# A change to a kernel

A Trainium2 kernel in raw Bass. Each change is traced through the code before it is run; then its result is given, and at the end why.

## The inputs

From the reference program:

~~~python
D_MODEL = 1024
BATCH = 1
SEQ = 256
DEPTH = 2
MLA_HEADS = 16
MLA_Q_RANK = 384
MLA_KV_RANK = 256
MLA_NOPE = 64
MLA_ROPE = 32
MLA_QK = MLA_NOPE + MLA_ROPE
MLA_V = 64
ROPE_THETA = 10000.0
Q_BLOCK = 128
GLA_HEADS = 4
GLA_DK = D_MODEL // 2 // GLA_HEADS
GLA_DV = D_MODEL // GLA_HEADS
GLA_GATE_RANK = 16
GLA_TAU = 16.0
GLA_CHUNK = 64
PEER_HEADS = 8
PEER_NKEYS = 128
PEER_EXPERTS = PEER_NKEYS * PEER_NKEYS
PEER_QDIM = 128
PEER_HALF = PEER_QDIM // 2
PEER_TOPK = 16
PEER_BLOCK = 128
NORM_EPS = 1e-6
N_MLA = (DEPTH + 1) // 2
N_GLA = DEPTH // 2
DEPTH_2 = 1
HEAD_DIM = 64
GRID_W = 64
NA_HEADS = 8
NA_KH_MAX = 8
NA_KW = 16
NA_QCB = NA_KW
NA_SPAN = 2 * NA_KW
SW_HEADS = 8
SW_KV_HEADS = 2
SW_WINDOW = 128
SW_BLOCK = 128
T5_BUCKETS = 32
T5_MAX_DIST = 128
FFN_HIDDEN = -(-8 * D_MODEL // (3 * 256)) * 256
A_W = NA_HEADS * HEAD_DIM
B_QW = SW_HEADS * HEAD_DIM
B_KVW = SW_KV_HEADS * HEAD_DIM
IN_WIDTHS = [A_W, A_W, A_W, B_QW, B_KVW, B_KVW, D_MODEL, D_MODEL]
def setup_inputs(seed=0):
    out = dict(first_inputs(seed))
    for name, value in second_inputs(seed + 1).items():
        if name != "x":
            out[name + "_2"] = value
    return out
def setup_inputs(seed=0):
    import zlib
    import numpy as np
    out = dict(_drawn_inputs(seed))
    spreads = {}
    factors = {'mla_g_q_lat': 4.129,
     'mla_g_kv_lat': 3.557,
     'mla_g_qn': 4.443,
     'mla_g_kn': 4.407,
     'gla_b_g': 7.463,
     'gla_g_on': 4.278,
     'norm_mix_2': 5.561,
     'q_norm_a_2': 8.0,
     'k_norm_a_2': 8.0,
     'rpb_a_2': 6.506,
     'q_norm_b_2': 8.0,
     'k_norm_b_2': 8.0,
     'sink_b_2': 8.0,
     't5_table_2': 8.0,
     'norm_ffn_2': 8.0}
    for name, (base, spread) in spreads.items():
        noise = np.random.default_rng([zlib.crc32(name.encode()), seed]).standard_normal(out[name].shape)
        drawn = base * np.exp(spread * noise) if base else spread * noise
        out[name] = __import__('jax').numpy.asarray(drawn.astype(out[name].dtype))
    for name, factor in factors.items():
        out[name] = (out[name] * factor).astype(out[name].dtype)
    return out
~~~

## The kernel

This version passes the check below. Parts that the changes do not touch are left out, as marked.

~~~python
import math
from contextlib import ExitStack
import numpy as np
import concourse.bass as bass
from concourse import mybir
ALU = mybir.AluOpType
ACT = mybir.ActivationFunctionType
# ... lines 8 to 13 stand in the diff
D = 1024
KD = D // P
T = 256
NT = T // P
EPS = 1e-6
# ... lines 19 to 21 left out
R_Q, R_KV = 384, 256
W_DOWN = R_Q + R_KV + ROPE
H_G, DK_G, DV_G, R_G, TAU, CH = 4, 128, 256, 16, 16.0, 64
NCH = T // CH
G_Q, G_K, G_V, G_R, G_LOW = 0, 512, 1024, 2048, 3072
# ... lines 27 to 32 stand in the diff
W_IN2 = 4352
FFN = 2816
NFT = FFN // P
NEG = -1e30
COLS = {}
# ... lines 38 to 52 left out
        self.sem, self.base = sem, 0
    def at(self, n):
        return n + self.base
# ... lines 56 to 59 left out
        self.sem, self.count = sem, 0
# ... lines 61 to 66 left out
class Kernel:
    def __init__(self, nc, ctx, dram):
        self.nc, self.ctx, self.dram = nc, ctx, dram
        self.signals, self.named = {}, {}
        self.bank = [ctx.enter_context(nc.psum_tensor(f"bank{i}", [P, 512], F32)) for i in range(8)]
# ... lines 72 to 91 left out
    def sb(self, ctx, name, shape, dt=F32):
        self.named[name] = self.named.get(name, 0) + 1
        return ctx.enter_context(self.nc.sbuf_tensor(f"{name}_{self.named[name]}", shape, dt))
    def sig(self, name):
        if name not in self.signals:
            self.signals[name] = Signal(self.ctx.enter_context(self.nc.semaphore(name)))
        return self.signals[name]
# ... lines 99 to 162 left out
def split_hi(k, act, n):
# ... lines 164 to 169 left out
    act.activation(k.hi[:, n % RING, 0:x * e], k.raw[:, n % RAW, 0:x * e], ACT.Copy).then_inc(k.hi_done, 1)
def split_lo(k, eng, n):
# ... lines 172 to 175 left out
    eng.tensor_tensor(k.lo[:, n % RING, 0:x * e], k.raw[:, n % RAW, 0:x * e],
                      k.hi[:, n % RING, 0:x * e].bitcast(F32), ALU.subtract).then_inc(k.lo_at[n][0], 1)
class Norm:
    def __init__(self, k, gain, base):
        self.k, self.gain, self.banks = k, k.col(gain), k.bank[base:base + 4]
        self.squared, self.summed, self.rooted, self.spread, self.turned, self.hi, self.lo = (
            k.sig(f"no_{x}") for x in ("squared", "summed", "rooted", "spread", "turned", "hi", "lo"))
# ... lines 183 to 186 left out
    def roots(self, pool):
        k = self.k
        pool.wait_ge(self.squared.sem, self.squared.at(1))
        pool.wait_ge(self.summed.sem, self.summed.at(1))
        k.pool_chain.link(pool, pool.tensor_scalar(k.mean[:], k.mean[:], EPS, None, ALU.add))
        pool.tensor_tensor(k.rstd[:], k.mean[:], k.minus_half[:, 0:NT], ALU.pow).then_inc(self.rooted.sem, 1)
    def diagonals(self, dve):
        k = self.k
        dve.tensor_tensor_reduce(
            out=k.xl[:, 0:4].rearrange("p c t -> p (c t)"), in0=k.h[:, 1], in1=k.h[:, 1], scale=1.0 / D, scalar=0.0,
            op0=ALU.mult, op1=ALU.add, accum_out=k.mean[:, 1:2]).then_inc(self.summed.sem, 1)
# ... lines 198 to 200 left out
        last.then_inc(self.spread.sem, 1)
    def turn(self, pe, c0, c1):
        k = self.k
        pe.wait_ge(self.spread.sem, self.spread.at(1))
        for c in range(c0, c1):
# ... lines 206 to 210 left out
            last.then_inc(self.turned.sem, 1)
    def high(self, act):
        k = self.k
        for c in range(KD):
            act.wait_ge(self.turned.sem, self.turned.at(c + 1))
# ... lines 216 to 249 left out
def transposes(k, jobs):
    turned, act_out, dve_out = k.sig("tr_turned"), k.sig("tr_act_out"), k.sig("tr_dve_out")
# ... lines 252 to 254 left out
    with k.nc.Block() as block:
        @block.scalar
        def _(act):
            for n, (_, act_copy, _) in enumerate(jobs):
                if act_copy:
                    act.wait_ge(turned.sem, turned.at(n + 1))
                    act_copy(act, k.bank[n % nb]).then_inc(act_out.sem, 1)
        @block.vector
        def _(dve):
            for n, (_, act_copy, dve_copy) in enumerate(jobs):
                if dve_copy:
                    dve.wait_ge(turned.sem, turned.at(n + 1))
# ... lines 267 to 270 left out
        def _(pe):
            for n, (blocks, _, _) in enumerate(jobs):
# ... lines 273 to 277 left out
                last.then_inc(turned.sem, 1)
# ... lines 279 to 285 left out
        def act_copy(act, bank, c=c):
            return act.activation(xh[:, c, :], bank[:, 0:T], ACT.Copy, scale=gain[:, c:c + 1])
        def dve_copy(dve, bank, c=c):
# ... lines 289 to 292 left out
def norm_groups(k, groups):
    sq, rs, ln = k.sig("nm_squared"), k.sig("nm_summed"), k.sig("nm_rstd")
    with k.nc.Block() as block:
        @block.scalar
        def _(act):
# ... lines 298 to 303 left out
            for _, _, _, _, sums in groups:
                act.activation(sums, sums, ACT.Exp, scale=-0.5).then_inc(ln.sem, 1)
        @block.vector
        def _(dve):
            for n, (_, _, _, work, sums) in enumerate(groups):
                dve.wait_ge(sq.sem, sq.at(n + 1))
                dve.tensor_reduce(sums, work, AX_X, ALU.add).then_inc(rs.sem, 1)
# ... lines 311 to 320 left out
def norm_split(k, gain):
    rooted = k.sig("ns_rooted")
    with ExitStack() as ctx:
        y = k.sb(ctx, "ns_y", [P, NT, D])
        s = k.sb(ctx, "ns_s", [P, NT])
        with k.nc.Block() as block:
            @block.scalar
            def _(act):
# ... lines 329 to 331 left out
                act.activation(s[:], s[:], ACT.Exp, scale=-0.5).then_inc(rooted.sem, 1)
# ... lines 333 to 340 left out
def gemm(k, xh, xl, kt, w, n_out, width, out, add=False):
# ... lines 342 to 350 left out
    with ExitStack() as ctx:
# ... lines 352 to 354 left out
        def chunked(eng, body, after=None):
# ... lines 356 to 364 left out
        with k.nc.Block() as block:
# ... lines 366 to 380 left out
            def _(act):
                def evacuate(c, like):
                    if not add:
                        act.wait_ge(used.sem, used.at((c + 1) * kt))
                        act.activation(out[:, 0, bass.ds(c * width, width)], k.bank[2 * (like % 2)][:, 0:width],
                                       ACT.Copy).then_inc(act_freed.sem, 1)
                def body(c, like):
                    for u in range(kt):
# ... lines 389 to 393 left out
                        act.activation(wh[:, slot, :], raw[:, (like * per + u // blk) % ring, u % blk, :],
                                       ACT.Copy).then_inc(hi.sem, 1)
# ... lines 396 to 399 left out
            def _(dve):
# ... lines 401 to 410 left out
                def body(c, like):
                    for u in range(kt):
                        n, slot = c * kt + u, (like * kt + u) % 2
                        dve.wait_ge(hi.sem, hi.at(n + 1))
                        dve.tensor_tensor(wl[:, slot, :], raw[:, (like * per + u // blk) % ring, u % blk, :],
                                          wh[:, slot, :].bitcast(F32), ALU.subtract).then_inc(lo.sem, 1)
# ... lines 417 to 447 left out
def attention(k, heads, q_of, k_of, v_of, bias_of, scale, oh, ol, sink=None):
    scored, masked, powered, scaled = k.sig("at_scored"), k.sig("at_masked"), k.sig("at_powered"), k.sig("at_scaled")
    turned, copied, valued = k.sig("at_turned"), k.sig("at_copied"), k.sig("at_valued")
    high, low = k.sig("at_high"), k.sig("at_low")
    R = 3
    S, PT, O = k.bank[0:3], k.bank[3:5], k.bank[5:7]
    with ExitStack() as ctx:
# ... lines 455 to 463 left out
        with k.nc.Block() as block:
            @block.tensor
            def _(pe):
                def scores(h):
# ... lines 468 to 472 left out
                    last.then_inc(scored.sem, 1)
# ... lines 474 to 483 left out
                for h in range(heads):
# ... lines 485 to 493 left out
                    last.then_inc(turned.sem, 1)
# ... lines 495 to 498 left out
            def _(dve):
                def link(ins):
                    k.dve_chain.link(dve, ins)
                def mask(h):
                    r = h % R
                    s = s_sb[:, r]
                    dve.wait_ge(scored.sem, scored.at(h + 1))
                    if h >= R:
                        dve.wait_ge(powered.sem, powered.at(h - R + 1))
# ... lines 508 to 513 left out
                    dve.tensor_scalar(npeak[:, r], peak[:, r], -1.0, None, ALU.mult).then_inc(masked.sem, 1)
                def normalise(h):
                    r = h % R
                    dve.wait_ge(powered.sem, powered.at(h + 1))
# ... lines 518 to 537 left out
            def _(act):
                def power(h):
                    r = h % R
                    act.wait_ge(masked.sem, masked.at(h + 1))
                    if h >= R:
                        act.wait_ge(turned.sem, turned.at(h - R + 1))
# ... lines 544 to 548 left out
                    last.then_inc(powered.sem, 1)
                def high_part(c):
                    act.wait_ge(valued.sem, valued.at(2 * c + 2))
                    act.activation(oh[:, c, :], O[c % 2][:, 0:T], ACT.Copy).then_inc(high.sem, 1)
                power(0)
                power(1)
                for h in range(heads):
                    act.wait_ge(turned.sem, turned.at(h + 1))
# ... lines 557 to 659 left out
def head_norm_rope(k, down, kv, q, kk, cs):
# ... lines 661 to 672 left out
    with ExitStack() as ctx:
# ... lines 674 to 680 left out
        def rope(eng, chain, x, t):
            for a in range(NT):
                x1, x2 = x[:, a, :, NOPE:NOPE + HALF], x[:, a, :, NOPE + HALF:QK]
                sin, cos = (cs[:, a, s].unsqueeze(1).broadcast_to([P, H_MLA, HALF]) for s in range(2))
                for n, (f, g) in enumerate(((x1, cos), (x2, sin), (x2, cos), (x1, sin))):
                    last = eng.tensor_tensor(t[:, n], f, g, ALU.mult)
                chain.link(eng, last)
                eng.tensor_tensor(x1, t[:, 0], t[:, 1], ALU.subtract)
# ... lines 689 to 694 left out
            def _(pool):
                rope(pool, k.pool_chain, kk, t[:, 1])
GROUP = 4
GROUPS = T // GROUP
Q_SLABS = 8
# ... lines 700 to 705 stand in the diff
    def take(self, n, dt=F32):
        part = self.flat[:, self.at:self.at + n]
        self.at += n
        return part if dt is F32 else part.bitcast(dt)
def peer(k, l, s0):
# ... lines 711 to 726 stand in the diff
        spare = Carver(hidden[:, NK // 2:, :].rearrange("p i t -> p (i t)"))
        qt = spare.take(H_P * T).rearrange("p (h t) -> p h t", h=H_P)
        keys = spare.take(2 * NK)
        s = spare.take(NT * H_P * 2 * NK).rearrange("p (a h c n) -> p a h c n", a=NT, h=H_P, c=2)
        top = spare.take(G * 2 * TOPK).rearrange("p (g c x) -> p g c x", g=G, c=2)
        at = spare.take(G * 2 * TOPK, U32).rearrange("p (g c x) -> p g c x", g=G, c=2)
# ... lines 733 to 740 left out
        numbers = k.bank[3][:, 0:NK]
        few = k.bank[3][:, 0:TOPK]
        atf = k.bank[6][:].rearrange("p (g c x) -> p g c x", g=G, c=2)
        def first_ps(i):
            return k.bank[i % 3][:, 0:T]
        def second_ps(a, c):
# ... lines 747 to 754 stand in the diff
            @block.sync
            def _(sp):
                if s0 == 0:
                    for n in range(AHEAD):
                        load_slab(k, sp, n)
                sp.wait_ge(zeroed.sem, zeroed.at(1))
                for c in range(2):
                    sp.dma_start(keys[c * 64:(c + 1) * 64, c * NK:(c + 1) * NK],
                                 k.dram["sub_keys"][l, :, c, :]).then_inc(keyed.sem, 16)
# ... lines 764 to 766 left out
            def _(pe):
# ... lines 768 to 788 left out
                def scores(h):
# ... lines 790 to 792 left out
                    last.then_inc(scored.sem, 1)
                def first(i):
                    r = (u0 + i) % RING
                    if i >= 3:
                        j = i - 3
                        if j > LEAD:
                            pe.wait_ge(gated.sem, gated_before(j))
                        else:
                            pe.wait_ge(bent.sem, bent.at(j + 1))
# ... lines 802 to 810 left out
                def turn_slots():
                    pe.wait_ge(ranked.sem, ranked.at(1))
                    for c in range(2):
                        for a in range(NT):
                            pe.transpose(k.bank[6][:, c * T + a * P:c * T + (a + 1) * P],
                                         expert[:, c, a * H_P:(a + 1) * H_P].rearrange("p g x -> p (g x)"), k.ident[:])
                    for a in range(NT):
                        last = pe.transpose(k.bank[7][:, a * P:(a + 1) * P],
                                            gate[:, a * H_P:(a + 1) * H_P].rearrange("p g x -> p (g x)"), k.ident[:])
# ... lines 820 to 830 stand in the diff
                    pe.wait_ge(m_lo.sem, m_lo.at(v + 1))
                    pe.wait_ge(k.hi_done, v0 + v + 1)
                    for c in range(2):
                        half = slice(c * 512, (c + 1) * 512)
                        for a in range(NT):
                            tok = slice(a * P, (a + 1) * P)
# ... lines 837 to 839 left out
                    for c in range(2):
                        half = slice(c * 512, (c + 1) * 512)
                        for a in range(NT):
                            tok = slice(a * P, (a + 1) * P)
                            last = pe.matmul(second_ps(a, c), mh[:, v % 2, tok], lo[:, r, half], start=False,
                                             stop=(v == NK - 1))
# ... lines 846 to 852 left out
                pe.wait_ge(keyed.sem, keyed.at(32))
                pe.wait_ge(q_act.sem, q_act.at(2))
                pe.wait_ge(q_dve.sem, q_dve.at(2))
# ... lines 856 to 858 left out
                pe.wait_ge(s_act.sem, s_act.at(2))
                pe.wait_ge(s_dve.sem, s_dve.at(2))
                for h in range(4, H_P):
                    scores(h)
                for i in range(2, NK):
# ... lines 864 to 871 stand in the diff
            def _(pool):
                pool.memset(keys, 0.0).then_inc(zeroed.sem, 1)
                norm.roots(pool)
                pool.iota(count[:], [[1, NK]], base=0, channel_multiplier=0).then_inc(counted.sem, 1)
                for i in range(NK):
                    split_lo(k, pool, u0 + i)
            @block.scalar
            def _(act):
                def turned_query(c):
                    act.wait_ge(k.eaten, s0 + 4 * c + 4)
                    act.activation(qt[:, 4 * c:4 * c + 2].rearrange("p h t -> p (h t)"), k.bank[4 + 2 * c][:], ACT.Copy)\
                        .then_inc(q_act.sem, 1)
                def keep_scores(h):
                    act.wait_ge(scored.sem, scored.at(h + 1))
                    act.activation(s[:, :, h].rearrange("p a c n -> p a (c n)"),
                                   k.bank[4 + h % 4][:].rearrange("p (a n) -> p a n", a=NT), ACT.Copy)\
                        .then_inc(s_act.sem, 1)
                def bend(i):
                    g = grouped(i)
                    act.wait_ge(k.eaten, u0 + i + 1)
                    ps, cut = first_ps(i), g * GROUP
                    if cut:
                        last = act.activation(ps[:, 0:cut], ps[:, 0:cut], ACT.Gelu)
                    if cut < T:
                        last = act.activation(hidden[:, i, cut:], ps[:, cut:], ACT.Gelu)
# ... lines 897 to 905 stand in the diff
                    if v > LEAD:
                        act.wait_ge(gated.sem, gated_before(v))
                    if v >= 2:
                        act.wait_ge(k.eaten, v0 + v - 1)
                    act.activation(mh[:, v % 2], hidden[:, v], ACT.Copy).then_inc(m_hi.sem, 1)
# ... lines 911 to 915 left out
                for n in range(SLABS):
# ... lines 917 to 925 left out
                        keep_scores(4)
                        keep_scores(6)
                    i = n - U0
                    if 0 <= i < NK:
                        bend(i)
# ... lines 931 to 938 stand in the diff
            def _(dve):
                def ordered(steps):
                    for ins in steps:
                        last = ins
                    k.dve_chain.link(dve, last)
                def turned_query(c):
                    dve.wait_ge(k.eaten, s0 + 4 * c + 4)
                    dve.tensor_copy(qt[:, 4 * c + 2:4 * c + 4].rearrange("p h t -> p (h t)"), k.bank[5 + 2 * c][:])\
                        .then_inc(q_dve.sem, 1)
                def keep_scores(h):
                    dve.wait_ge(scored.sem, scored.at(h + 1))
                    dve.tensor_copy(s[:, :, h].rearrange("p a c n -> p a (c n)"),
                                    k.bank[4 + h % 4][:].rearrange("p (a n) -> p a n", a=NT)).then_inc(s_dve.sem, 1)
                def top16(rows):
                    ordered(dve.max(m[:, 0:8], v) for v, m, _ in rows)
                    ordered(dve.max_index(i[:, 0:8], m[:, 0:8], v) for v, m, i in rows)
                    ordered(dve.match_replace(v, m[:, 0:8], v, -3.0e38) for v, m, _ in rows)
                    ordered(dve.max(m[:, 8:16], v) for v, m, _ in rows)
                    ordered(dve.max_index(i[:, 8:16], m[:, 8:16], v) for v, m, i in rows)
                def rank():
                    dve.wait_ge(counted.sem, counted.at(1))
                    ordered([dve.tensor_copy(numbers, count[:])])
                    dve.wait_ge(s_act.sem, s_act.at(4))
                    dve.wait_ge(s_dve.sem, s_dve.at(4))
                    top16([(s[:, g // H_P, g % H_P, c], top[:, g, c], at[:, g, c]) for g in range(G) for c in range(2)])
                    wide = [P, G, TOPK, TOPK]
                    ordered([dve.tensor_copy(atf, at),
                             dve.tensor_tensor(cand, top[:, :, 0].unsqueeze(3).broadcast_to(wide),
                                               top[:, :, 1].unsqueeze(2).broadcast_to(wide), ALU.add)])
                    top16([(cand[:, g].rearrange("p a b -> p (a b)"), best[:, g], pos[:, g]) for g in range(G)])
                    dve.tensor_tensor(gate, best, best[:, :, 0:1].broadcast_to([P, G, TOPK]), ALU.subtract)\
                       .then_inc(raised.sem, 1)
                    ordered([dve.tensor_scalar(half[:, 0], pos, 4, None, ALU.logical_shift_right),
                             dve.tensor_scalar(half[:, 1], pos, 15, None, ALU.bitwise_and)])
                    ordered([dve.tensor_copy(halff, half)])
                    for c in range(2):
                        ordered([dve.tensor_tensor(cand, halff[:, c].unsqueeze(3).broadcast_to(wide),
                                                   few.unsqueeze(1).unsqueeze(1).broadcast_to(wide), ALU.is_equal)])
                        ordered([dve.tensor_tensor(cand, cand, atf[:, :, c].unsqueeze(2).broadcast_to(wide), ALU.mult)])
                        ordered([dve.tensor_reduce(expert[:, c], cand, AX_X, ALU.add)])
                    dve.wait_ge(powered.sem, powered.at(1))
                    ordered([dve.tensor_reduce(total, gate, AX_X, ALU.add)])
                    ordered([dve.reciprocal(total, total)])
                    dve.tensor_tensor(gate, gate, total.unsqueeze(2).broadcast_to([P, G, TOPK]), ALU.mult)\
# ... lines 983 to 1000 stand in the diff
                    dve.wait_ge(spread.sem, spread.at(grouped(i)))
# ... lines 1002 to 1012 stand in the diff
                        .then_inc(m_lo.sem, 1)
                norm.diagonals(dve)
                if s0 == 0:
                    for n in range(RING):
                        split_lo(k, dve, n)
                norm.low(dve)
                for n in range(RING, Q_SLABS):
                    split_lo(k, dve, s0 + n)
                    if n == 5:
                        turned_query(0)
                turned_query(1)
                for h in range(1, H_P, 2):
                    keep_scores(h)
                rank()
# ... lines 1027 to 1039 stand in the diff
                        split_middle(i - NK + 2)
                for v in range(NK):
                    if v + 2 < NK:
                        split_middle(v + 2)
                    split_lo(k, dve, v0 + v + RING)
                dve.wait_ge(k.eaten, end)
                for a in range(NT):
                    for c in range(2):
                        o = k.h[:, a, c * 512:(c + 1) * 512]
                        k.dve_chain.link(dve, dve.tensor_tensor(o, o, second_ps(a, c), ALU.add))
    norm.close()
# ... lines 1051 to 1057 stand in the diff
    for x in (q_act, q_dve):
        x.advance(2)
    for x in (s_act, s_dve):
        x.advance(4)
    scored.advance(H_P)
    keyed.advance(32)
# ... lines 1064 to 1066 left out
def gla(k, s0):
    norm = Norm(k, "attn1", 4)
    names = ("w2", "q_act", "q_dve", "k_act", "k_dve", "low", "made", "folded", "cut", "logged", "summed", "powered",
             "scaled", "v_act", "v_dve", "masked", "weighed", "copied", "selected", "turned", "keyed_act", "keyed_dve",
             "added", "carried", "opened", "gained", "mixed", "squared", "rooted", "gated", "rolled", "y_hi", "y_lo")
    (w2_in, q_act, q_dve, k_act, k_dve, low_out, made, folded, cut, logged, summed, powered, scaled, v_act, v_dve, masked,
     weighed, copied, selected, turned, keyed_act, keyed_dve, added, carried, opened, gained, mixed, squared, rooted,
     gated, rolled, y_hi, y_lo) = (k.sig(f"gl_{x}") for x in names)
    end = s0 + G_SLABS
    N = H_G * NT
    with ExitStack() as ctx:
# ... lines 1078 to 1092 left out
        at = k.sb(ctx, "gl_at", [P, N, P])
# ... lines 1094 to 1111 left out
        with k.nc.Block() as block:
# ... lines 1113 to 1118 left out
            def _(pe):
# ... lines 1120 to 1175 left out
                def weigh():
# ... lines 1177 to 1189 left out
                    last.then_inc(turned.sem, 1)
# ... lines 1191 to 1207 left out
                def roll(u):
                    pe.wait_ge(gated.sem, gated.at(u + 1))
# ... lines 1210 to 1227 left out
                pe.wait_ge(q_act.sem, q_act.at(1))
                pe.wait_ge(q_dve.sem, q_dve.at(1))
# ... lines 1230 to 1271 left out
            def _(pool):
# ... lines 1273 to 1277 left out
                for r in range(2):
                    part = at[r * CH:(r + 1) * CH, :, r * CH:(r + 1) * CH]
# ... lines 1280 to 1283 left out
                for c in range(2):
                    for a in range(NT):
                        pool.wait_ge(opened.sem, opened.at(2 * c + a + 1))
                        part = sr[:, a, c * 512:(c + 1) * 512].rearrange("p (h d) -> p h d", d=DV_G)
# ... lines 1288 to 1294 left out
            def _(act):
                def link(ins):
                    k.act_chain.link(act, ins)
                def square(u):
                    act.wait_ge(mixed.sem, mixed.at(u + 1))
                    for x in range(2):
                        link(act.activation(junk[:], k.bank[u][:, x * DV_G:(x + 1) * DV_G], ACT.Square,
                                            scale=DV_G ** -0.5, accum_out=mean[:, u, x:x + 1]))
                    act.sem_inc(squared.sem, 1)
                def high(u):
                    p, a = UNITS[u]
                    act.wait_ge(rolled.sem, rolled.at(u + 1))
                    act.activation(k.xh[:, 4 * p:4 * p + 4, a * P:(a + 1) * P],
                                   k.bank[u][:].rearrange("p (c t) -> p c t", t=P), ACT.Copy).then_inc(y_hi.sem, 1)
                norm.squares(act)
                norm.high(act)
                for g in range(G_SLABS):
# ... lines 1312 to 1319 left out
                    if g == 3:
                        act.wait_ge(k.eaten, s0 + 4)
                        act.activation(qt[:, 0:2].rearrange("p h t -> p (h t)"), k.bank[0][:], ACT.Copy)\
                           .then_inc(q_act.sem, 1)
                    if g == LOW_SLAB:
                        act.wait_ge(k.eaten, s0 + LOW_SLAB + 1)
                        act.activation(low[:], k.bank[4][0:R_G, 0:T], ACT.Copy).then_inc(low_out.sem, 1)
# ... lines 1327 to 1340 left out
                    if g == V_SLAB + 1:
                        act.wait_ge(summed.sem, summed.at(1))
                        act.activation(flat(qd), chunked(b), ACT.Exp, scale=1.0 / TAU).then_inc(powered.sem, 1)
                    if g == V_SLAB + 2:
                        act.activation(flat(ki), chunked(b), ACT.Exp, scale=-1.0 / TAU).then_inc(powered.sem, 1)
                    if g == V_SLAB + 3:
                        act.wait_ge(k.eaten, s0 + V_SLAB + 4)
                        act.activation(v[:, 0, 0:512], k.bank[0][:], ACT.Copy).then_inc(v_act.sem, 1)
                    if g == V_SLAB + 4:
                        act.wait_ge(summed.sem, summed.at(2))
                        act.activation(flat(kd), chunked(left), ACT.Exp, scale=1.0 / TAU).then_inc(powered.sem, 1)
                        act.activation(decay[:], b[:, :, :, CH - 1], ACT.Exp, scale=1.0 / TAU).then_inc(powered.sem, 1)
                    if g == V_SLAB + 7:
                        act.wait_ge(k.eaten, s0 + R_SLAB)
                        act.activation(v[:, 0, 512:D], k.bank[2][:], ACT.Copy).then_inc(v_act.sem, 1)
                    if g == R_SLAB:
# ... lines 1357 to 1363 left out
                        act.wait_ge(turned.sem, turned.at(1))
# ... lines 1365 to 1377 left out
            def _(dve):
                def link(ins):
                    k.dve_chain.link(dve, ins)
                def gate(u):
# ... lines 1382 to 1390 left out
                    last.then_inc(gated.sem, 1)
                def low_part(u):
                    p, a = UNITS[u]
                    dve.wait_ge(y_hi.sem, y_hi.at(u + 1))
                    part = slice(4 * p, 4 * p + 4), slice(a * P, (a + 1) * P)
                    dve.tensor_tensor(k.xl[:, part[0], part[1]], k.bank[u][:].rearrange("p (c t) -> p c t", t=P),
                                      k.xh[:, part[0], part[1]].bitcast(F32), ALU.subtract).then_inc(y_lo.sem, 1)
                norm.diagonals(dve)
                norm.low(dve)
                for g in range(G_SLABS):
# ... lines 1401 to 1408 left out
                    if g == 3:
                        dve.wait_ge(k.eaten, s0 + 4)
                        dve.tensor_copy(qt[:, 2:4].rearrange("p h t -> p (h t)"), k.bank[1][:]).then_inc(q_dve.sem, 1)
# ... lines 1412 to 1421 left out
                    if g == V_SLAB:
                        dve.wait_ge(masked.sem, masked.at(1))
                        dve.tensor_tensor_scan(chunked(b), chunked(fresh), flat(z), 0.0, ALU.mult, ALU.add)\
                           .then_inc(summed.sem, 1)
                    if g == V_SLAB + 1:
                        dve.wait_ge(summed.sem, summed.at(1))
                        dve.tensor_tensor(left[:], b[:, :, :, CH - 1:CH].broadcast_to([P, H_G, NCH, CH]), b[:],
                                          ALU.subtract).then_inc(summed.sem, 1)
                    if g == V_SLAB + 2:
                        dve.wait_ge(powered.sem, powered.at(1))
                        dve.scalar_tensor_tensor(out=flat(qd), in0=flat(qt), scalar=DK_G ** -0.5, in1=flat(qd),
                                                 op0=ALU.mult, op1=ALU.mult).then_inc(scaled.sem, 1)
                    if g == V_SLAB + 3:
                        dve.wait_ge(k.eaten, s0 + V_SLAB + 4)
                        dve.tensor_copy(v[:, 1, 0:512], k.bank[1][:]).then_inc(v_dve.sem, 1)
                        dve.wait_ge(powered.sem, powered.at(2))
                        dve.wait_ge(k_act.sem, k_act.at(1))
                        dve.tensor_tensor(flat(ki), flat(kt), flat(ki), ALU.mult).then_inc(scaled.sem, 1)
                    if g == V_SLAB + 5:
                        dve.wait_ge(powered.sem, powered.at(4))
                        dve.tensor_tensor(flat(kd), flat(kt), flat(kd), ALU.mult).then_inc(scaled.sem, 1)
# ... lines 1443 to 1445 left out
                    if g == R_SLAB + 1:
                        dve.wait_ge(turned.sem, turned.at(1))
# ... lines 1448 to 1487 left out
def second_block(k, s0):
# ... lines 1489 to 1498 left out
    with ExitStack() as ctx:
# ... lines 1500 to 1556 left out
        with k.nc.Block() as block:
# ... lines 1558 to 1567 left out
            def _(pe):
# ... lines 1569 to 1629 left out
                def scores(i):
# ... lines 1631 to 1635 left out
                    last.then_inc(scored.sem, 1)
                def turn(i):
                    pe.wait_ge(powered.sem, powered.at(i + 1))
# ... lines 1639 to 1645 left out
                    last.then_inc(turned.sem, 1)
# ... lines 1647 to 1746 left out
            def _(pool):
                pool.memset(block1[:], 0.0).then_inc(zeroed.sem, 1)
                norm.roots(pool)
                pool.wait_ge(zeroed.sem, zeroed.at(1))
                for x in range(2):
                    part = slice(x * DH, (x + 1) * DH)
                    k.pool_chain.link(pool, pool.memset(block1[part, part], 1.0 / DH))
                pool.sem_inc(ones.sem, 1)
                for i in range(N_HEADS):
                    pool.wait_ge(bias_in[i % 4].sem, bias_in[i % 4].at(i // 4 * 16 + 16))
                    pool.tensor_scalar(nbias[:, i], nbias[:, i], -1.0, None, ALU.mult).then_inc(bias_up.sem, 1)
# ... lines 1758 to 1761 left out
            def _(act):
# ... lines 1763 to 1772 left out
                def power(i):
                    act.wait_ge(masked.sem, masked.at(i + 1))
                    if i >= 2:
                        act.wait_ge(turned.sem, turned.at(i - 1))
# ... lines 1777 to 1779 left out
                    last.then_inc(powered.sem, 1)
                def copy_turned(i):
                    act.wait_ge(turned.sem, turned.at(i + 1))
# ... lines 1783 to 1794 left out
                for g in range(B2_SLABS):
# ... lines 1796 to 1810 left out
                    if g == AV + 3:
                        act.wait_ge(k.eaten, s0 + g + 1)
                        act.activation(va[:, 0], k.bank[2][:], ACT.Copy).then_inc(va_act.sem, 1)
# ... lines 1814 to 1826 left out
                    if g == BA + 1:
                        act.wait_ge(sunk.sem, sunk.at(1))
                        act.activation(esink[:], esink[:], ACT.Exp).then_inc(raised.sem, 1)
# ... lines 1830 to 1837 left out
            def _(dve):
# ... lines 1839 to 1846 left out
                def mask(i):
                    dve.wait_ge(scored.sem, scored.at(i + 1))
                    dve.wait_ge(bias_up.sem, bias_up.at(i + 1))
                    if i >= 2:
                        dve.wait_ge(powered.sem, powered.at(i - 1))
# ... lines 1852 to 1857 left out
                def copy_turned(i):
                    dve.wait_ge(turned.sem, turned.at(i + 1))
# ... lines 1860 to 1871 left out
                def low_out(f):
                    for a in range(NT):
                        dve.wait_ge(o_hi.sem, o_hi.at(2 * f + a + 1))
                        part = slice(a * P, (a + 1) * P)
                        dve.tensor_tensor(ol[:, f, :, part], k.bank[6 + a][:].rearrange("p (c t) -> p c t", t=P),
                                          oh[:, f, :, part].bitcast(F32), ALU.subtract).then_inc(o_lo.sem, 1)
# ... lines 1878 to 1889 left out
                for g in range(B2_SLABS):
# ... lines 1891 to 1919 left out
                    if g == BA + 1:
                        for m in range(2):
                            if m == 0:
                                dve.wait_ge(k.eaten, s0 + g + 1)
                            dve.tensor_tensor(ya[:, m], ya_ps(m), gates[:, 0, m], ALU.mult).then_inc(ya_done.sem, 1)
                        dve.wait_ge(raised.sem, raised.at(1))
# ... lines 1926 to 1929 left out
                    if g == BA + 3:
                        for m in range(2, 4):
                            if m == 2:
                                dve.wait_ge(k.eaten, s0 + g + 1)
                            dve.tensor_tensor(ya[:, m], ya_ps(m), gates[:, 1, m - 2], ALU.mult).then_inc(ya_done.sem, 1)
                    if g in (BB + 1, BB + 3):
# ... lines 1936 to 1942 left out
                        for m in (2 * c, 2 * c + 1):
                            dve.wait_ge(y_hi.sem, y_hi.at(m + 1))
                            dve.tensor_tensor(k.xl[:, 2 * m:2 * m + 2].rearrange("p c t -> p (c t)"), yb[:, m],
                                              k.xh[:, 2 * m:2 * m + 2].bitcast(F32).rearrange("p c t -> p (c t)"),
                                              ALU.subtract).then_inc(y_lo.sem, 1)
                for c in range(2):
                    dve.wait_ge(k.eaten, end - 1 + c)
                    for a in range(NT):
                        part = k.h[:, a, c * 512:(c + 1) * 512]
# ... lines 1952 to 1973 left out
def ffn(k, s0, out):
    norm = Norm(k, "ffn2", 4)
    names = ("bent", "middle", "m_hi", "m_lo", "stepped", "done", "stored")
    bent_up, middle, m_hi, m_lo, stepped, done, stored = (k.sig(f"ff_{x}") for x in names)
    order = ffn_order()
    end = s0 + len(order)
    with ExitStack() as ctx:
        bent = k.sb(ctx, "ff_bent", [P, 2, T])
# ... lines 1982 to 1988 left out
        with k.nc.Block() as block:
# ... lines 1990 to 2066 left out
            def _(dve):
# ... lines 2068 to 2080 left out
                for a in range(NT):
                    dve.wait_ge(stepped.sem, stepped.at(a + 1))
                    for c in range(2):
                        part = k.h[:, a, c * 512:(c + 1) * 512]
# ... lines 2085 to 2155 left out
~~~

## The check

Each version is built for the chip and then run in the instruction-level simulator with its race detector on. The run must end, and the outputs must be finite and agree with the reference within bounds. A version can fail by a data race, a semaphore race, a deadlock, NaN or inf, wrong values, a read of memory that it has not written, or a refusal by the build. The simulator fills memory that was never written with NaN and refuses most reads of bytes that still belong to an earlier tile.

## Change 1, to the kernel above

~~~diff
--- before.py
+++ after.py
@@ -8,6 +8,7 @@
 AX_X = mybir.AxisListType.X
 F32 = mybir.dt.float32
 F32R = mybir.dt.float32r
+F16 = mybir.dt.float16
 I32 = mybir.dt.int32
 U32 = mybir.dt.uint32
 P = 128
@@ -27,6 +28,7 @@
 W_GLA = G_LOW + R_G
 H_P, NK, TOPK = 8, 128, 16
 SLOTS = H_P * TOPK
+GATE_UP = 2.0 ** 14
 DH, H_A, H_B, KV_B = 64, 8, 8, 2
 A_W = H_A * DH
 A_Q, A_K, A_V, B_Q, B_K, B_V, GATE_A, GATE_B = 0, 512, 1024, 1536, 2048, 2176, 2304, 3328
@@ -700,6 +702,9 @@
 U0, V0 = Q_SLABS, Q_SLABS + NK
 SLABS = Q_SLABS + 2 * NK
 LEAD = 46
+def slab_of(g):
+    return LEAD + g * 5 // 4
+GROUP_AT = {slab_of(g): g for g in range(GROUPS)}
 class Carver:
     def __init__(self, flat):
         self.flat, self.at = flat, 0
@@ -711,16 +716,18 @@
     norm = Norm(k, f"ffn{l}", 0)
     G = NT * H_P
     names = ("q_act", "q_dve", "zeroed", "keyed", "scored", "s_act", "s_dve", "counted", "raised", "powered",
-             "ranked", "turned", "hotted", "summed", "spread", "applied", "bent", "gated", "m_hi", "m_lo")
-    (q_act, q_dve, zeroed, keyed, scored, s_act, s_dve, counted, raised, powered, ranked, turned, hotted, summed,
-     spread, applied, bent, gated, m_hi, m_lo) = (k.sig(f"pe_{x}") for x in names)
+             "ranked", "turned", "equal", "hotted", "lowered", "summed", "spread", "applied", "bent", "gated", "m_hi", "m_lo")
+    (q_act, q_dve, zeroed, keyed, scored, s_act, s_dve, counted, raised, powered, ranked, turned, equal, hotted,
+     lowered, summed, spread, applied, bent, gated, m_hi, m_lo) = (k.sig(f"pe_{x}") for x in names)
     hi, lo = k.hi, k.lo
     u0, v0, end = s0 + U0, s0 + V0, s0 + SLABS
     with ExitStack() as ctx:
         hidden = k.sb(ctx, "pe_hidden", [P, NK, T])
-        hot_j = k.sb(ctx, "pe_hot_j", [P, 2, GROUP, NK])
-        hot_i = k.sb(ctx, "pe_hot_i", [P, 2, GROUP, NK])
-        slots = k.sb(ctx, "pe_slots", [P, 3, T])
+        hot_j = k.sb(ctx, "pe_hot_j", [P, 2, GROUP, NK], F16)
+        hot_h = k.sb(ctx, "pe_hot_h", [P, 2, GROUP, NK], F16)
+        hot_l = k.sb(ctx, "pe_hot_l", [P, 2, GROUP, NK], F16)
+        slots = k.sb(ctx, "pe_slots", [P, 4, T])
+        gate_16 = k.sb(ctx, "pe_gate_16", [P, T], F16)
         mh = k.sb(ctx, "pe_mh", [P, 2, T], F32R)
         ml = k.sb(ctx, "pe_ml", [P, 2, T], F32R)
         count = k.sb(ctx, "pe_count", [P, NK], I32)
@@ -747,8 +754,10 @@
             return k.bank[4 + 2 * a + c][:]
         def group_ps(g):
             return k.bank[4 + g % 2]
+        def hot_ps(g):
+            return k.bank[6 + g % 2]
         def grouped(i):
-            return min(max(i - LEAD, 0), GROUPS)
+            return sum(slab_of(g) < i for g in range(GROUPS))
         def gated_before(i):
             return gated.at(i - LEAD)
         with k.nc.Block() as block:
@@ -820,11 +829,13 @@
                     last.then_inc(turned.sem, 1)
                 def sums(g):
                     pe.wait_ge(hotted.sem, hotted.at(g + 1))
+                    pe.wait_ge(lowered.sem, lowered.at(g + 1))
                     if g >= 2:
                         pe.wait_ge(applied.sem, applied.at(g - 1))
                     for t in range(GROUP):
-                        last = pe.matmul(group_ps(g)[:, t * NK:(t + 1) * NK], hot_j[:, g % 2, t], hot_i[:, g % 2, t],
-                                         start=True, stop=True)
+                        for hot in (hot_h, hot_l):
+                            last = pe.matmul(group_ps(g)[:, t * NK:(t + 1) * NK], hot_j[:, g % 2, t], hot[:, g % 2, t],
+                                             start=(hot is hot_h), stop=(hot is hot_l))
                     last.then_inc(summed.sem, 1)
                 def second(v):
                     r = (v0 + v) % RING
@@ -864,8 +875,8 @@
                     first(i)
                     if i == LEAD - 1:
                         turn_slots()
-                    if LEAD <= i < LEAD + GROUPS:
-                        sums(i - LEAD)
+                    if i in GROUP_AT:
+                        sums(GROUP_AT[i])
                 for v in range(NK):
                     second(v)
             @block.gpsimd
@@ -897,9 +908,18 @@
                     last.then_inc(bent.sem, 1)
                 def keep_sums(g):
                     act.wait_ge(summed.sem, summed.at(g + 1))
-                    act.activation(hidden[:, LEAD + g + 1:, g * GROUP:(g + 1) * GROUP],
-                                   group_ps(g)[:].rearrange("p (t i) -> p i t", t=GROUP)[:, LEAD + g + 1:], ACT.Copy)\
-                        .then_inc(spread.sem, 1)
+                    act.activation(hidden[:, slab_of(g) + 1:, g * GROUP:(g + 1) * GROUP],
+                                   group_ps(g)[:].rearrange("p (t i) -> p i t", t=GROUP)[:, slab_of(g) + 1:], ACT.Copy,
+                                   scale=1.0 / GATE_UP).then_inc(spread.sem, 1)
+                def low_gates(g):
+                    act.wait_ge(hotted.sem, hotted.at(g + 1))
+                    if g >= 2:
+                        act.wait_ge(summed.sem, summed.at(g - 1))
+                    for t in range(GROUP):
+                        c = g * GROUP + t
+                        last = act.activation(hot_l[:, g % 2, t], hot_ps(g)[:, t * NK:(t + 1) * NK], ACT.Copy,
+                                              scale=slots[:, 3, c:c + 1])
+                    last.then_inc(lowered.sem, 1)
                 def split_middle(v):
                     if v == 0:
                         act.wait_ge(applied.sem, applied.at(GROUPS))
@@ -931,8 +951,13 @@
                         if i == LEAD - 10:
                             act.wait_ge(raised.sem, raised.at(1))
                             act.activation(gate, gate, ACT.Exp).then_inc(powered.sem, 1)
-                        if LEAD <= i < LEAD + GROUPS:
-                            keep_sums(i - LEAD)
+                        if i == LEAD - 1:
+                            low_gates(0)
+                            low_gates(1)
+                        if i in GROUP_AT:
+                            keep_sums(GROUP_AT[i])
+                            if GROUP_AT[i] + 2 < GROUPS:
+                                low_gates(GROUP_AT[i] + 2)
                         if i >= NK - 2:
                             split_middle(i - NK + 2)
             @block.vector
@@ -983,18 +1008,23 @@
                        .then_inc(ranked.sem, 1)
                     dve.wait_ge(turned.sem, turned.at(1))
                     ordered([dve.tensor_copy(slots[:, 0:2].rearrange("p c t -> p (c t)"), k.bank[6][:]),
-                             dve.tensor_copy(slots[:, 2], k.bank[7][:, 0:T])])
+                             dve.tensor_scalar(gate_16[:], k.bank[7][:, 0:T], GATE_UP, None, ALU.mult)])
+                    ordered([dve.tensor_copy(slots[:, 2], gate_16[:]),
+                             dve.scalar_tensor_tensor(out=slots[:, 3], in0=k.bank[7][:, 0:T], scalar=GATE_UP,
+                                                      in1=gate_16[:], op0=ALU.mult, op1=ALU.subtract)])
+                def over(x, g):
+                    return slots[:, x, g * GROUP:(g + 1) * GROUP].unsqueeze(2).broadcast_to([P, GROUP, NK])
                 def one_hots(g):
                     if g >= 2:
+                        dve.wait_ge(lowered.sem, lowered.at(g - 1))
                         dve.wait_ge(summed.sem, summed.at(g - 1))
-                    mine = slice(g * GROUP, (g + 1) * GROUP)
-                    dve.tensor_tensor(hot_j[:, g % 2], numbers.unsqueeze(1).broadcast_to([P, GROUP, NK]),
-                                      slots[:, 1, mine].unsqueeze(2).broadcast_to([P, GROUP, NK]), ALU.is_equal)
-                    for t in range(GROUP):
-                        c = g * GROUP + t
-                        last = dve.tensor_scalar(hot_i[:, g % 2, t], numbers, slots[:, 0, c:c + 1],
-                                                 slots[:, 2, c:c + 1], ALU.is_equal, ALU.mult)
-                    last.then_inc(hotted.sem, 1)
+                    each = numbers.unsqueeze(1).broadcast_to([P, GROUP, NK])
+                    dve.tensor_tensor(hot_ps(g)[:].rearrange("p (t i) -> p t i", t=GROUP), each, over(0, g),
+                                      ALU.is_equal).then_inc(equal.sem, 1)
+                    dve.tensor_tensor(hot_j[:, g % 2], each, over(1, g), ALU.is_equal)
+                    dve.wait_ge(equal.sem, equal.at(g + 1))
+                    dve.tensor_tensor(hot_h[:, g % 2], hot_ps(g)[:].rearrange("p (t i) -> p t i", t=GROUP), over(2, g),
+                                      ALU.mult).then_inc(hotted.sem, 1)
                 def gate_slab(i):
                     cut = grouped(i) * GROUP
                     dve.wait_ge(bent.sem, bent.at(i + 1))
@@ -1002,11 +1032,12 @@
                     dve.tensor_tensor(hidden[:, i, 0:cut], hidden[:, i, 0:cut], first_ps(i)[:, 0:cut], ALU.mult)\
                         .then_inc(gated.sem, 1)
                 def apply(g):
-                    dve.wait_ge(bent.sem, bent.at(LEAD + g + 1))
+                    dve.wait_ge(bent.sem, bent.at(slab_of(g) + 1))
                     dve.wait_ge(spread.sem, spread.at(g + 1))
-                    part = hidden[:, 0:LEAD + g + 1, g * GROUP:(g + 1) * GROUP]
-                    dve.tensor_tensor(part, part, group_ps(g)[:].rearrange("p (t i) -> p i t", t=GROUP)
-                                      [:, 0:LEAD + g + 1], ALU.mult).then_inc(applied.sem, 1)
+                    part = hidden[:, 0:slab_of(g) + 1, g * GROUP:(g + 1) * GROUP]
+                    dve.scalar_tensor_tensor(out=part, in0=group_ps(g)[:].rearrange("p (t i) -> p i t", t=GROUP)
+                                             [:, 0:slab_of(g) + 1], scalar=1.0 / GATE_UP, in1=part, op0=ALU.mult,
+                                             op1=ALU.mult).then_inc(applied.sem, 1)
                 def split_middle(v):
                     dve.wait_ge(m_hi.sem, m_hi.at(v + 1))
                     dve.tensor_tensor(ml[:, v % 2], hidden[:, v], mh[:, v % 2].bitcast(F32), ALU.subtract)\
@@ -1027,13 +1058,13 @@
                 one_hots(0)
                 one_hots(1)
                 for i in range(LEAD, NK):
+                    g = GROUP_AT.get(i)
+                    if g is not None and g + 2 < GROUPS:
+                        one_hots(g + 2)
                     if i > LEAD:
                         gate_slab(i)
-                    g = i - LEAD
-                    if g < GROUPS:
+                    if g is not None:
                         apply(g)
-                        if g + 2 < GROUPS:
-                            one_hots(g + 2)
                     if i >= NK - 3:
                         split_lo(k, dve, u0 + i + RING)
                     if i >= NK - 2:
@@ -1051,7 +1082,7 @@
     for x in (bent, m_hi, m_lo):
         x.advance(NK)
     gated.advance(NK - LEAD - 1)
-    for x in (hotted, summed, spread, applied):
+    for x in (equal, hotted, lowered, summed, spread, applied):
         x.advance(GROUPS)
     for x in (zeroed, counted, raised, powered, ranked, turned):
         x.advance(1)
~~~

### Trace

**1. The hunks.**
- Constants: `F16`, `GATE_UP = 2.0 ** 14`, `slab_of(g) = LEAD + g * 5 // 4`, `GROUP_AT`.
- New semaphores `equal` and `lowered`.
- `hot_j` becomes F16. `hot_i` gives way to F16 `hot_h` and `hot_l`. `slots` grows to 4 rows. `gate_16` is new.
- `hot_ps(g)` is bank `6 + g % 2`. `grouped(i)` counts groups with `slab_of(g) < i`.
- PE `sums`: waits on `lowered`, two accumulating matmuls per token, issued at `i in GROUP_AT`.
- ScalarE: `keep_sums` is scaled. `low_gates` is new and reads `hot_ps(g)` and `slots[:, 3]`.
- VectorE: `rank` fills `slots[:, 2:4]`. `one_hots` writes `hot_ps(g)`, `hot_j`, `hot_h`. `apply` uses `scalar_tensor_tensor`.
- VectorE loop: `one_hots(g + 2)` moves ahead of `gate_slab(i)` and `apply(g)`.
- The `advance` list gains both new signals.

**2. Indices.** GROUPS = 256 / 4 = 64. `slab_of` gives 46, 47, 48, 49, 51 for g = 0..4, and 46 + 315 // 4 = 124 for g = 63. All values are distinct and below NK = 128. `grouped(47)` = 1, `grouped(50)` = `grouped(51)` = 4, `grouped(125)` = 64. `gate_slab` runs for i = 47..127, which is 81 increments and equals `NK - LEAD - 1`. Each of `equal`, `hotted`, `lowered`, `summed`, `spread`, `applied` rises 64 times, matching `advance(GROUPS)`.

**3. Coverage of `hidden`.** `keep_sums(g)` writes rows above `slab_of(g)`; for g = 63 these are rows 125..127. `bend(i)` writes columns from `grouped(i) * GROUP` on. For i > `slab_of(g)` the columns of g lie below the cut, so `gate_slab(i)` multiplies what `keep_sums(g)` wrote, after `spread.at(grouped(i))`. For i ≤ `slab_of(g)`, `bend` writes them and `apply(g)` multiplies after `bent.at(slab_of(g) + 1)`. Every element is written once and gated once.

**4. Operands.** In `one_hots` the first two instructions take `numbers` (bank 3) as the only PSUM tensor input, with `slots` in SBUF. The PSUM output is F32. The `hot_h` instruction, `apply` and the `slots[:, 3]` instruction each have one PSUM input, which meets the limit stated in the Trainium skill, "PSUM — Partial Sum Buffer". All F16 writes go to SBUF. Both matmul operands are F16 and the output is 128 F32 columns. `low_gates` uses an F32 `[P, 1]` SBUF scale. SBUF per partition: the hot tiles go from 8192 to 6144 bytes, `slots` gains 1024 and `gate_16` 512, a net fall of 512 bytes.

**5. Accumulation and values.** The pair for token t is start then stop, and the next token's start comes only after it. A start clears bits, not data, so finished columns stay readable. Gates are at most 1, so `gate_16` is at most 16384 and fits F16. `slots[:, 3]` holds the residual, at most 8 in size. High plus low restores about 22 bits, and `1.0 / GATE_UP` undoes the scale in both readers. No overflow arises.

**6. Does `one_hots(0)` overwrite banks 6 and 7 too early?** The last readers in `rank` are inside `ordered([...])`, which ends in `k.dve_chain.link(dve, last)`. `atf` in bank 6 was read before `ranked`. The body of `link` is left out. `gate_16` is written in the first `ordered` and read in the second; `slots[:, 3]` reaches ScalarE behind `hotted`. Nothing printed leaves these open.

**7. Banks 6 and 7 between VectorE and ScalarE.** `low_gates(g)` reads bank `6 + g % 2` after `hotted.at(g + 1)`, which is attached to the last VectorE access of that bank for group g. `one_hots(g + 2)` rewrites it after `lowered.at(g + 1)`. The same-engine read of `hot_ps(g)` follows `dve.wait_ge(equal.sem, equal.at(g + 1))`. `hot_j`, `hot_h` and `hot_l` are rewritten only after `summed.at(g - 1)`. After the last group, `second(0)` writes banks 6 and 7 behind `m_lo`, which follows `apply(63)`, hence `spread`, `summed` and `lowered` of group 63. These are ordered.

**8. Does ScalarE block at i = 45?** `low_gates(0)` and `low_gates(1)` wait for `hotted` 1 and 2. VectorE needs `turned`, which PE raises in `turn_slots` after `first(45)`. `first(45)` needs `bent.at(43)`, raised earlier. `turn_slots` needs `ranked`, which needs `powered`, raised at i = 36. So `hotted` arrives without further ScalarE work.

**9. The steady loop, first trips.** PE order: `first(46)`, `sums(0)`, `first(47)`, `sums(1)`, `first(48)`, `sums(2)`.
- `sums(0)` needs `hotted` 1 and `lowered` 1, both met.
- ScalarE at i = 46: `bend(46)`, `keep_sums(0)`, then `low_gates(2)`, which needs `hotted` 3 and `summed` 1.
- VectorE at i = 46: `one_hots(2)` needs `lowered` 1 and `summed` 1, both met, and raises `hotted` 3. `apply(0)` needs `bent` 47 and `spread` 1, both raised before `low_gates(2)`.
- i = 47: `one_hots(3)` needs `summed` 2. `sums(1)` follows `first(47)`, which needs only `bent.at(45)`. Then `gate_slab(47)` and `apply(1)` follow `bend(47)` and `keep_sums(1)`.
- `sums(2)` needs `applied` 1 and `lowered` 3, both raised at i = 46.

**10. Middle and last trips.** At i = 50 no group is due. `first(50)` needs `gated_before(47)` = 1, from `gate_slab(47)`, which depends only on slab 47 and group 0. At i = 51, g = 4: `sums(4)` needs `hotted` 5 and `lowered` 5 from i = 48, and `applied` 3 from i = 48. `one_hots(6)` needs `summed` 5, which PE raises after `first(51)`, needing `gate_slab(48)`, already earlier in the VectorE stream. The last `one_hots(63)` falls at g = 61, i = 122. `split_middle(0)` at i = 126 needs `applied` 64, raised at i = 124. ScalarE's `split_hi` calls in this loop are left out. No printed wait points forward in a cycle.

**11. Banks 4 and 5.** PE writes `group_ps(g)` after `applied.at(g - 1)`. ScalarE reads it after `summed`, VectorE after `spread`, so the three engines take turns.

**12. Bank 3.** `numbers` is read by VectorE alone in the printed lines, and `first_ps` uses banks 0 to 2. The moved `one_hots` meets no other engine there.

**13. Neighbours after the reorder.** `gate_slab(i)` covers columns below `grouped(i) * GROUP`; `apply(g)` at the same i has g = `grouped(i)` and touches the next four columns, so the two are disjoint. `apply(g)` stops at row `slab_of(g)`, and later `gate_slab` calls use higher rows. `apply(63)` precedes `gate_slab(125)` and `one_hots(0)` precedes `one_hots(1)` with no shared output. No wait was removed with the old `hot_i` loop.

**14. Weighing.** No fault follows from the printed lines. The riskiest new access is VectorE's rewrite of `hot_ps(g)` while ScalarE may still read that bank. It is closed by `dve.wait_ge(lowered.sem, lowered.at(g - 1))`, with `act.wait_ge(hotted.sem, hotted.at(g + 1))` on the other side. The residual risks are the unseen `split_hi` waits and the build's treatment of F16 matmul operands. The forecast is a pass.

Verdict before the run: it passes the check (chance of passing: 80 in 100).

### Result

The version passed the check. It also gave the right result on a Trainium2 chip.

## Why change 1 passed

A near version failed with a data race:

~~~text
PsumBankConflict: PSUM bank conflict (core 0): Activation READ(bank6) and the earlier DVE READ(bank6) both use PSUM bank 6, partitions 0-31, and nothing orders them: the earlier instruction is DVE instruction #518 and engine Activation is only synchronized with DVE instructions through #516.
Prior Instruction I-11449 : DVE TensorTensor wait:S[pe_equal]>=1 out=[dt.float16@pe_hot_h_1_set:[[1024, 128], [1, 512]]] in=[dt.float32@bank6_set:[[512, 128], [1, 512]], dt.float32@pe_slots_1_set+512:[[1024, 128], [1, 4], [0, 128]]] op=AluOpType.mult  update:S[pe_hotted]++1
[cut]
~~~

From that version to this one (the hunks that bear on the fault; one other is left out):

~~~diff
--- before.py
+++ after.py
@@ -913,5 +913,5 @@
                                    scale=1.0 / GATE_UP).then_inc(spread.sem, 1)
                 def low_gates(g):
-                    act.wait_ge(equal.sem, equal.at(g + 1))
+                    act.wait_ge(hotted.sem, hotted.at(g + 1))
                     if g >= 2:
                         act.wait_ge(summed.sem, summed.at(g - 1))
@@ -1015,15 +1015,12 @@
                 def over(x, g):
                     return slots[:, x, g * GROUP:(g + 1) * GROUP].unsqueeze(2).broadcast_to([P, GROUP, NK])
-                def first_hots(g):
+                def one_hots(g):
                     if g >= 2:
                         dve.wait_ge(lowered.sem, lowered.at(g - 1))
-                    dve.tensor_tensor(hot_ps(g)[:].rearrange("p (t i) -> p t i", t=GROUP),
-                                      numbers.unsqueeze(1).broadcast_to([P, GROUP, NK]), over(0, g), ALU.is_equal)\
-                       .then_inc(equal.sem, 1)
-                def second_hots(g):
-                    if g >= 2:
                         dve.wait_ge(summed.sem, summed.at(g - 1))
-                    dve.tensor_tensor(hot_j[:, g % 2], numbers.unsqueeze(1).broadcast_to([P, GROUP, NK]), over(1, g),
-                                      ALU.is_equal)
+                    each = numbers.unsqueeze(1).broadcast_to([P, GROUP, NK])
+                    dve.tensor_tensor(hot_ps(g)[:].rearrange("p (t i) -> p t i", t=GROUP), each, over(0, g),
+                                      ALU.is_equal).then_inc(equal.sem, 1)
+                    dve.tensor_tensor(hot_j[:, g % 2], each, over(1, g), ALU.is_equal)
                     dve.wait_ge(equal.sem, equal.at(g + 1))
                     dve.tensor_tensor(hot_h[:, g % 2], hot_ps(g)[:].rearrange("p (t i) -> p t i", t=GROUP), over(2, g),
~~~

The most fragile place is `hot_ps(g)`, bank `6 + g % 2`. VectorE writes it, VectorE reads it for `hot_h`, and ScalarE reads it in `low_gates`. The Trainium skill, "PSUM — Partial Sum Buffer", states the deciding rule: two engines on one bank and quadrant at once collide, read against read included. The message applies the same rule.

`act.wait_ge(hotted.sem, hotted.at(g + 1))` keeps this right. `hotted` is raised by the `hot_h` multiply, the last VectorE access of that bank for group g. The next rewrite waits on `dve.wait_ge(lowered.sem, lowered.at(g - 1))`.

The near version waited on `equal.at(g + 1)`. That proves the one-hot data is written, but leaves the `hot_h` read free to overlap. The message names that read: I-11449, with `wait:S[pe_equal]>=1`, output `pe_hot_h_1_set`, input `bank6_set` and update `pe_hotted`, so group 0. It is DVE instruction #518, and Activation is synchronized only through #516. By the code, #516 is likely the `is_equal` write that raises `equal`, with the `hot_j` compare between them. The Activation read is likely `low_gates(0)`; its line is cut.

The near version on a chip: not run. The skill page reports status 1004 and wrong read data for such pairs.

The trace in hindsight. One clause is false, without effect on the verdict: step 10 says `gate_slab(47)` depends only on slab 47 and group 0, but after the reorder it stands behind `one_hots(3)` in the VectorE stream, which waits on `lowered` 2 and `summed` 2 of group 1. Both arrive before `first(50)`, so no cycle follows. Step 7 decided it: `hotted` sits on the last VectorE access of the bank, and `lowered` guards the rewrite. Step 14 ranked the rewrite as riskiest, while the near run failed on the read against read, which step 7 closed without stating that rule.

Some steps rested on left-out lines. Step 6 relied on the body of `link`. Step 8 ("without further ScalarE work") and step 9 ("needs only `bent.at(45)`") cover only the printed waits of `first`. Step 10 relied on the `split_hi` waits, and step 12 on the norm's use of bank 3.

The pass and the chip result settle both open doubts: F16 matmul operands build, and the run ended without deadlock.

To carry over. When a change lets a second engine read a PSUM bank, check that its wait covers the first engine's last access to that bank, reads included, and not merely the write that produced the data.
